# Two-layer trunk: recurrent and attention mixer, squared-ReLU MLP, gated per-layer embedding

A Trainium2 kernel in Tile, and a series of changes to it. Each change is traced through the code, then its result is given.

Weights arrive as 502 units of [128, 2048] that `load` brings in on the sync queue; `split_half` turns each 1024-column half into an F32R pair `hi`/`lo` on ScalarE and VectorE, and `mm3` forms each product with three accumulating matmuls (the product into `v_` writes them out in place). `half` looks two halves ahead through `ahead`, with three slots each for `raw`, `hi` and `lo`. Per layer, `mixer` runs eight groups of two heads (convolution, gated recurrence, latent attention, gates), then `residual`, `mlp` in four chunks and `ple` update `x` in SBUF. `Norm` gathers squares as `x` is updated, or as the latents `r` are formed; `root` and `spread` then turn them into a broadcast scale, which for `x` is `R`, applied after the matmuls. The main loop runs under `tc.manual_schedule()`, and Tile supplies the semaphores and hands out slots by tag.

## The inputs

The reference program's inputs, by name, type and shape:

~~~text
x: float32 [1, 256, 2048]
p: float32 [2, 1, 256, 256]
positions: int32 [1, 256]
g_mix: float32 [2, 2048]
w_in: float32 [2, 2048, 9280]
g_q: float32 [2, 512]
w_qb: float32 [2, 512, 3072]
g_kv: float32 [2, 512]
w_kvb: float32 [2, 512, 4096]
conv_w: float32 [2, 4, 2048]
conv_b: float32 [2, 2048]
w_a: float32 [2, 16, 128, 128]
b_a: float32 [2, 2048]
w_x: float32 [2, 16, 128, 128]
b_x: float32 [2, 2048]
lru_lambda: float32 [2, 2048]
w_out: float32 [2, 2048, 2048]
g_mlp: float32 [2, 2048]
w_up: float32 [2, 2048, 8192]
w_down: float32 [2, 8192, 2048]
g_ple: float32 [2, 2048]
w_ple_gate: float32 [2, 2048, 2048]
w_ple_proj: float32 [2, 256, 2048]
g_final: float32 [2048]
~~~

## The kernel

This version passes the check below.

~~~python
import itertools
import math
from contextlib import ExitStack, nullcontext
from fractions import Fraction
import concourse.bass as bass
import concourse.tile as tile
from concourse import mybir
from concourse._compat import with_exitstack
from concourse.masks import make_causal_mask, make_identity
F32 = mybir.dt.float32
F32R = mybir.dt.float32r
I32 = mybir.dt.int32
AF = mybir.ActivationFunctionType
ALU = mybir.AluOpType
PSUM = bass.MemoryType.PSUM
P = 128
S = 256
D = 2048
KT = D // P
DEPTH = 2
HEADS = 16
GROUPS = HEADS // 2
D_FF = 8192
CHUNKS = D_FF // D
EPS = 1e-6
ROPE_HALF = 32
THETA = 10000.0
SCALE = 192.0 ** -0.5
NEG = -1.0e30
GELU_C = math.sqrt(2.0 / math.pi)
ROUND = 12582912.0
PC = {}
_c = 0
for _n, _w in (
    ("g_mix", 16), ("g_mlp", 16), ("g_ple", 16), ("g_q", 4), ("g_kv", 4),
    ("conv_w", 64), ("conv_b", 16), ("b_a", 16), ("b_x", 16), ("lam", 16),
):
    PC[_n] = (_c, _w)
    _c += _w
NPC = _c
UNITS_PER_LAYER = 4 + 4 + 1 + GROUPS * 10 + 16 + CHUNKS * 32 + 18
_PI = Fraction(
    "3.14159265358979323846264338327950288419716939937510582097494459230781640628620899"
)
def _parts(x, bits, n):
    out = []
    x = Fraction(x)
    for i in range(n):
        if x == 0:
            out.append(0.0)
            continue
        b = bits if i < n - 1 else 24
        m, e = math.frexp(float(x))
        q = Fraction(2) ** (e - b)
        v = Fraction(round(x / q)) * q
        out.append(float(v))
        x -= v
    return out
def _centered(x):
    x = x - math.floor(x)
    return x - 1 if x > Fraction(1, 2) else x
@with_exitstack
def trunk_kernel(ctx: ExitStack, tc: tile.TileContext, xT, pT, pos, par, gfin, invf, wu, out, cfg):
    nc = tc.nc
    const = ctx.enter_context(tc.tile_pool(name="const", bufs=1))
    wraw = ctx.enter_context(tc.tile_pool(name="wraw", bufs=cfg.get("raw", 3)))
    wsp = ctx.enter_context(tc.tile_pool(name="wsp", bufs=cfg.get("sp", 3)))
    tmp = ctx.enter_context(tc.tile_pool(name="tmp", bufs=cfg.get("tmp", 6)))
    att = ctx.enter_context(tc.tile_pool(name="att", bufs=1))
    tiny = ctx.enter_context(tc.tile_pool(name="tiny", bufs=4))
    ps_mm = ctx.enter_context(tc.tile_pool(name="ps_mm", bufs=3, space=PSUM))
    ps_s = ctx.enter_context(tc.tile_pool(name="ps_s", bufs=2, space=PSUM))
    ps_t = ctx.enter_context(tc.tile_pool(name="ps_t", bufs=1, space=PSUM))
    ps_o = ctx.enter_context(tc.tile_pool(name="ps_o", bufs=1, space=PSUM))
    ps_r = ctx.enter_context(tc.tile_pool(name="ps_r", bufs=1, space=PSUM))
    V, A, T, G = nc.vector, nc.scalar, nc.tensor, nc.gpsimd
    def f(ap):
        return ap.bitcast(F32)
    n_units = DEPTH * UNITS_PER_LAYER
    raws, halves = {}, {}
    nxt = {"dma": 0, "half": 0, "unit": 0}
    LA, PD = cfg.get("la", 2), cfg.get("pd", 2)
    def load(i):
        t = wraw.tile([P, 2048], F32, tag="raw", name=f"raw{i}")
        nc.sync.dma_start(out=t, in_=wu[i])
        raws[i] = t
    def split_half(h):
        i, s = divmod(h, 2)
        while nxt["dma"] <= min(i, n_units - 1):
            load(nxt["dma"])
            nxt["dma"] += 1
        src = raws[i][:, s * 1024:(s + 1) * 1024]
        hi = wsp.tile([P, 1024], F32R, tag="hi", name=f"hi{h}")
        lo = wsp.tile([P, 1024], F32R, tag="lo", name=f"lo{h}")
        A.activation(hi, src, AF.Copy)
        V.tensor_tensor(out=lo, in0=src, in1=f(hi), op=ALU.subtract)
        halves[h] = (hi, lo)
        if s == 1:
            raws.pop(i)
    def ahead(h):
        while nxt["half"] <= min(h, 2 * n_units - 1):
            split_half(nxt["half"])
            nxt["half"] += 1
        i = min(h // 2 + PD, n_units - 1)
        while nxt["dma"] <= i:
            load(nxt["dma"])
            nxt["dma"] += 1
    def half(h):
        ahead(h + LA)
        return halves.pop(h)
    def take():
        u = nxt["unit"]
        nxt["unit"] += 1
        return u
    def mm3(o, wh, wl, ah, al, start, stop):
        T.matmul(o, lhsT=wh, rhs=ah, start=start, stop=False)
        T.matmul(o, lhsT=wh, rhs=al, start=False, stop=False)
        T.matmul(o, lhsT=wl, rhs=ah, start=False, stop=stop)
    def mm_unit(o, act):
        u = take()
        for s in range(2):
            hi, lo = half(2 * u + s)
            for kk in range(8):
                k = 8 * s + kk
                c = slice(kk * P, (kk + 1) * P)
                mm3(o, hi[:, c], lo[:, c], act[0][:, k, :], act[1][:, k, :], k == 0, k == 15)
    def dup(r, n=2):
        return r.unsqueeze(1).to_broadcast([P, n, S])
    def wide(t):
        return t.rearrange("p (a s) -> p a s", s=S)
    def t512(name):
        return tmp.tile([P, 512], F32, tag="t", name=name)
    def t256(name):
        return tmp.tile([P, S], F32, tag="h", bufs=cfg.get("tmp2", 4), name=name)
    x = const.tile([P, KT, S], F32, name="x")
    bufA = tuple(const.tile([P, KT, S], F32R, name=n) for n in ("bufA_hi", "bufA_lo"))
    bufB = tuple(const.tile([P, KT, S], F32R, name=n) for n in ("bufB_hi", "bufB_lo"))
    parT = const.tile([P, DEPTH * NPC], F32, name="parT")
    gf = const.tile([P, KT], F32, name="gf")
    nc.sync.dma_start(out=parT, in_=par)
    for q in range(4):
        nc.sync.dma_start(out=x[:, 4 * q:4 * q + 4, :], in_=xT[:, 4 * q:4 * q + 4, :])
        if q == 0:
            load(0)
            nxt["dma"] = 1
    nc.sync.dma_start(out=gf, in_=gfin)
    def param(l, n, i=0, w=1):
        c, _ = PC[n]
        c += l * NPC + i
        return parT[:, c:c + w]
    ident = const.tile([P, P], F32, name="ident")
    make_identity(nc, ident)
    ones = const.tile([P, P], F32, name="ones")
    V.memset(ones, 1.0)
    mask = const.tile([P, S], F32, name="mask")
    V.memset(mask[:, 0:P], 0.0)
    make_causal_mask(nc, mask[:, P:S], NEG)
    perm = const.tile([P, P], F32, name="perm")
    G.memset(perm, 0.0)
    for j in range(4):
        o = -32 if j % 2 == 0 else 32
        G.affine_select(
            out=perm[:, 32 * j:32 * j + 32], in_=perm[:, 32 * j:32 * j + 32],
            compare_op=ALU.not_equal, fill=-1.0 if j % 2 == 0 else 1.0,
            base=-32 * j + o, pattern=[[-1, 32]], channel_multiplier=1,
        )
    ropeC = const.tile([P, S], F32, name="ropeC")
    ropeS = const.tile([P, S], F32, name="ropeS")
    def rope_tables():
        fr = const.tile([P, 1], F32, name="invf")
        nc.sync.dma_start(out=fr, in_=invf)
        slots = []
        for n, tag in enumerate(("xchi", "xclo", "vh", "vl")):
            w = att.tile([P, 512], F32, tag=tag, name=f"rope_w{n}")
            slots += [w[:, 0:S], w[:, S:512]]
        posi, ang, p2, p1, rem, turn, k, k2 = slots
        nc.sync.dma_start(out=posi.bitcast(I32), in_=pos.partition_broadcast(P))
        def rounded(o, src, by):
            V.tensor_scalar(out=o, in0=src, scalar1=by, scalar2=ROUND, op0=ALU.mult, op1=ALU.add)
            V.tensor_scalar(out=o, in0=o, scalar1=ROUND, scalar2=None, op0=ALU.subtract)
        def less(o, src, kk, c):
            V.scalar_tensor_tensor(out=o, in0=kk, scalar=-c, in1=src, op0=ALU.mult, op1=ALU.add)
        V.tensor_copy(ang, posi.bitcast(I32))
        V.tensor_scalar(out=ang, in0=ang, scalar1=fr, scalar2=None, op0=ALU.mult)
        rounded(p2, ang, 2.0 ** -20)
        less(rem, ang, p2, 2.0 ** 20)
        rounded(p1, rem, 2.0 ** -10)
        less(rem, rem, p1, 2.0 ** 10)
        yield
        for n, (p, e) in enumerate(((p2, 20), (p1, 10))):
            c = _parts(_centered(Fraction(2) ** e / (2 * _PI)), 12, 3)
            if n == 0:
                V.tensor_scalar(out=turn, in0=p, scalar1=c[0], scalar2=None, op0=ALU.mult)
            else:
                less(turn, turn, p, -c[0])
            rounded(k, turn, 1.0)
            less(turn, turn, k, 1.0)
            less(turn, turn, p, -c[1])
            less(turn, turn, p, -c[2])
            yield
        rounded(k, turn, 1.0)
        less(turn, turn, k, 1.0)
        c = _parts(2 * _PI, 12, 3)
        rounded(k2, rem, float(1 / (2 * _PI)))
        for v in c:
            less(rem, rem, k2, v)
        less(rem, rem, turn, -float(2 * _PI))
        rounded(k, rem, float(1 / (2 * _PI)))
        for v in c:
            less(rem, rem, k, v)
        yield
        V.tensor_scalar(out=k, in0=rem, scalar1=3.1415925, scalar2=-3.1415925, op0=ALU.min, op1=ALU.max)
        V.tensor_scalar(out=k2, in0=k, scalar1=-1.0, scalar2=None, op0=ALU.mult)
        V.tensor_tensor(out=k2, in0=k, in1=k2, op=ALU.max)
        V.tensor_scalar(out=k2, in0=k2, scalar1=-1.0, scalar2=math.pi / 2, op0=ALU.mult, op1=ALU.add)
        A.activation(ropeS, k, AF.Sin)
        A.activation(ropeC, k2, AF.Sin)
        yield
    cl = const.tile([P, DEPTH, 16], F32, name="cl")
    cl2 = const.tile([P, DEPTH, 16], F32, name="cl2")
    hba = const.tile([P, DEPTH, 16], F32, name="hba")
    hbx = const.tile([P, DEPTH, 16], F32, name="hbx")
    def lru_constants():
        for l in range(DEPTH):
            yield
            work = t512(f"lru_c{l}")
            used = [0]
            def t(n):
                used[0] += 16
                return work[:, used[0] - 16:used[0]]
            lam = param(l, "lam", 0, 16)
            V.tensor_scalar(out=hba[:, l, :], in0=param(l, "b_a", 0, 16), scalar1=0.5, scalar2=None, op0=ALU.mult)
            V.tensor_scalar(out=hbx[:, l, :], in0=param(l, "b_x", 0, 16), scalar1=0.5, scalar2=None, op0=ALU.mult)
            neg, mx, ab, w, d, rd, s, s2 = (t(n) for n in ("neg", "mx", "ab", "w", "d", "rd", "s", "s2"))
            V.tensor_scalar(out=neg, in0=lam, scalar1=-1.0, scalar2=None, op0=ALU.mult)
            V.tensor_tensor(out=ab, in0=lam, in1=neg, op=ALU.max)
            V.tensor_scalar(out=mx, in0=neg, scalar1=0.0, scalar2=None, op0=ALU.max)
            A.activation(w, ab, AF.Exp, scale=-1.0)
            V.tensor_scalar(out=d, in0=w, scalar1=2.0, scalar2=None, op0=ALU.add)
            V.reciprocal(rd, d)
            V.tensor_tensor(out=s, in0=w, in1=rd, op=ALU.mult)
            V.tensor_tensor(out=s2, in0=s, in1=s, op=ALU.mult)
            acc = t("acc")
            V.tensor_scalar(out=acc, in0=s2, scalar1=1.0 / 17, scalar2=1.0 / 15, op0=ALU.mult, op1=ALU.add)
            for n in (13, 11, 9, 7, 5, 3, 1):
                p = t("p")
                V.tensor_tensor(out=p, in0=acc, in1=s2, op=ALU.mult)
                acc = t("acc")
                V.tensor_scalar(out=acc, in0=p, scalar1=1.0 / n, scalar2=None, op0=ALU.add)
            sp = t("sp")
            V.tensor_tensor(out=sp, in0=acc, in1=s, op=ALU.mult)
            sq = t("sq")
            V.scalar_tensor_tensor(out=sq, in0=sp, scalar=2.0, in1=mx, op0=ALU.mult, op1=ALU.add)
            V.tensor_scalar(out=cl[:, l, :], in0=sq, scalar1=-4.0, scalar2=None, op0=ALU.mult)
            V.tensor_scalar(out=cl2[:, l, :], in0=sq, scalar1=-2.0, scalar2=None, op0=ALU.mult)
    class Norm:
        def __init__(self, name, n):
            self.name, self.n, self.acc = name, n, None
        def add(self, src):
            if self.acc is None:
                self.acc = const.tile([P, 512], F32, tag="nacc", bufs=2, name=f"nacc_{self.name}")
                A.activation(self.acc, src, AF.Square)
            else:
                sq = t512(f"sq_{self.name}")
                A.activation(sq, src, AF.Square)
                V.tensor_tensor(out=self.acc, in0=self.acc, in1=sq, op=ALU.add)
        def root(self):
            ms = ps_r.tile([P, 512], F32, tag="r", name=f"ms_{self.name}")
            for j in range(2):
                for h in range(2):
                    c = h * S + j * P
                    T.matmul(ms[:, j:j + 1], lhsT=self.acc[:, c:c + P], rhs=ones[:, 0:1], start=h == 0, stop=h == 1)
            work = tiny.tile([P, 32], F32, tag="nt", bufs=2, name=f"nt_{self.name}")
            used = [0]
            def t(n, d=F32):
                used[0] += 2
                w = work[:, used[0] - 2:used[0]]
                return w if d == F32 else w.bitcast(d)
            v = t("v")
            V.tensor_scalar(out=v, in0=ms[:, 0:2], scalar1=1.0 / self.n, scalar2=EPS, op0=ALU.mult, op1=ALU.add)
            sh = t("sh", I32)
            V.tensor_scalar(out=sh, in0=v.bitcast(I32), scalar1=1, scalar2=None, op0=ALU.logical_shift_right)
            y = t("y0", I32)
            V.tensor_scalar(out=y, in0=sh, scalar1=-1.0, scalar2=float(0x5F3759DF), op0=ALU.mult, op1=ALU.add)
            y = f(y)
            hv = t("hv")
            V.tensor_scalar(out=hv, in0=v, scalar1=-0.5, scalar2=None, op0=ALU.mult)
            for it in range(3):
                a, b, y2 = t(f"a{it}"), t(f"b{it}"), t(f"y{it}")
                V.tensor_tensor(out=a, in0=y, in1=y, op=ALU.mult)
                V.tensor_tensor(out=b, in0=a, in1=hv, op=ALU.mult)
                V.scalar_tensor_tensor(out=y2, in0=b, scalar=1.5, in1=y, op0=ALU.add, op1=ALU.mult)
                y = y2
            self.y = y
        def spread(self):
            rb = ps_r.tile([P, 512], F32, tag="r", name=f"rb_{self.name}")
            for j in range(2):
                dg = tiny.tile([P, P], F32, tag="dg", bufs=2, name=f"dg{j}_{self.name}")
                V.tensor_scalar(out=dg, in0=ident, scalar1=self.y[:, j:j + 1], scalar2=None, op0=ALU.mult)
                T.matmul(rb[:, j * P:(j + 1) * P], lhsT=ones, rhs=dg, start=True, stop=True)
            R = const.tile([P, S], F32, tag="Rc" if self.n < D else "R", name=f"R_{self.name}")
            A.activation(R, rb[:, 0:S], AF.Copy)
            return R
    def scaled_split(dst, t, src, g):
        A.activation(dst[0][:, t, :], src, AF.Copy, scale=g)
        V.scalar_tensor_tensor(out=dst[1][:, t, :], in0=src, scalar=g, in1=f(dst[0][:, t, :]), op0=ALU.mult, op1=ALU.subtract)
    def x_done(pair, dst, l, gname, norm):
        norm.add(x[:, 2 * pair:2 * pair + 2, :].rearrange("p a s -> p (a s)"))
        for t in (2 * pair, 2 * pair + 1):
            if gname is not None:
                scaled_split(dst, t, x[:, t, :], param(l, gname, t))
    PT = tuple(att.tile([P, 512], F32R, name=f"pt_{w}") for w in ("hi", "lo"))
    for w in PT:
        V.memset(f(w[:, 0:P]), 0.0)
    xbuf = att.tile([P, 2, 260], F32, name="xbuf")
    V.memset(xbuf[:, :, 0:4], 0.0)
    setup = itertools.chain(rope_tables(), lru_constants())
    def mixer(l, u, mg, norm):
        R = None
        raw = {}
        nq, nkv = Norm(f"q{l}", 512), Norm(f"kv{l}", 512)
        for which, nn in (("q", nq), ("kv", nkv)):
            for pr in range(2):
                ps = ps_mm.tile([P, 512], F32, tag="mm", name=f"c{which}{pr}_{l}")
                mm_unit(ps[:, 0:S], u)
                if R is None:
                    norm.root()
                mm_unit(ps[:, S:512], u)
                if R is None:
                    R = norm.spread()
                r = att.tile([P, 512], F32, tag={"q": "q", "kv": "k"}[which] + "hl"[pr], name=f"raw{which}{pr}_{l}")
                V.tensor_tensor(out=wide(r), in0=wide(ps), in1=dup(R), op=ALU.mult)
                nn.add(r)
                raw[which, pr] = r
                if l == 0:
                    next(setup, None)
                    next(setup, None)
        cn = {}
        def normed(which, nn, g):
            Rn = nn.spread()
            c = tuple(att.tile([P, 4, S], F32R, name=f"c{which}{w}_{l}", tag=f"c{which}{w}") for w in ("hi", "lo"))
            for pr in range(2):
                v = t512(f"cn{which}{pr}_{l}")
                for t in range(2):
                    V.scalar_tensor_tensor(
                        out=v[:, t * S:(t + 1) * S], in0=raw[which, pr][:, t * S:(t + 1) * S],
                        scalar=param(l, g, 2 * pr + t), in1=Rn, op0=ALU.mult, op1=ALU.mult,
                    )
                h, lo = (w[:, 2 * pr:2 * pr + 2, :].rearrange("p a s -> p (a s)") for w in c)
                A.activation(h, v, AF.Copy)
                V.tensor_tensor(out=lo, in0=v, in1=f(h), op=ALU.subtract)
            cn[which] = c
        ps = ps_mm.tile([P, 512], F32, tag="mm", name=f"kr_{l}")
        mm_unit(ps[:, 0:S], u)
        nkv.root()
        ykr = att.tile([P, S], F32, tag="oT", name=f"ykr_{l}")
        V.tensor_tensor(out=ykr, in0=ps[:, 0:S], in1=R, op=ALU.mult)
        krh, krl = (att.tile([P, S], F32R, name=f"kr{w}_{l}", tag=f"kr{w}") for w in ("hi", "lo"))
        def rotate(y, n, outs, name):
            sw = ps_r.tile([P, 512], F32, tag="r", name=f"sw_{name}")
            T.matmul(sw[:, 0:n * S], lhsT=perm, rhs=y, start=True, stop=True)
            t1 = t256(f"t1_{name}")
            t2 = t256(f"t2_{name}")
            V.tensor_tensor(out=wide(t1), in0=wide(y), in1=dup(ropeC, n), op=ALU.mult)
            V.tensor_tensor(out=wide(t2), in0=wide(sw[:, 0:n * S]), in1=dup(ropeS, n), op=ALU.mult)
            t3 = t256(f"t3_{name}")
            V.tensor_tensor(out=t3, in0=t1, in1=t2, op=ALU.add)
            A.activation(outs[0], t3, AF.Copy)
            V.tensor_tensor(out=outs[1], in0=t3, in1=f(outs[0]), op=ALU.subtract)
        def first_group_extras(step):
            if step == 0:
                normed("kv", nkv, "g_kv")
                nq.root()
                rotate(ykr, 1, (krh, krl), f"k{l}")
            elif step == 1:
                normed("q", nq, "g_q")
        for g in range(GROUPS):
            nm = f"{l}_{g}"
            h0 = 2 * g
            ps = ps_mm.tile([P, 512], F32, tag="mm", name=f"xb_{nm}")
            mm_unit(ps[:, 0:S], u)
            if g == 0:
                first_group_extras(0)
            mm_unit(ps[:, S:512], u)
            if g == 0:
                first_group_extras(1)
            V.tensor_tensor(out=xbuf[:, :, 4:260], in0=wide(ps), in1=dup(R), op=ALU.mult)
            xc = att.tile([P, 512], F32, tag="rec", name=f"xc_{nm}")
            for t in range(2):
                w = [param(l, "conv_w", 16 * j + h0 + t) for j in range(4)]
                a0 = t256(f"cv0{t}_{nm}")
                V.tensor_scalar(out=a0, in0=xbuf[:, t, 4:260], scalar1=w[3], scalar2=param(l, "conv_b", h0 + t), op0=ALU.mult, op1=ALU.add)
                a1 = t256(f"cv1{t}_{nm}")
                V.scalar_tensor_tensor(out=a1, in0=xbuf[:, t, 3:259], scalar=w[2], in1=a0, op0=ALU.mult, op1=ALU.add)
                V.scalar_tensor_tensor(out=a0, in0=xbuf[:, t, 2:258], scalar=w[1], in1=a1, op0=ALU.mult, op1=ALU.add)
                V.scalar_tensor_tensor(out=xc[:, t * S:(t + 1) * S], in0=xbuf[:, t, 1:257], scalar=w[0], in1=a0, op0=ALU.mult, op1=ALU.add)
            xch, xcl = (att.tile([P, 512], F32R, name=f"xc{w}_{nm}", tag=f"xc{w}") for w in ("hi", "lo"))
            A.activation(xch, xc, AF.Copy)
            V.tensor_tensor(out=xcl, in0=xc, in1=f(xch), op=ALU.subtract)
            un = take()
            hi, lo = half(2 * un)
            ps = ps_mm.tile([P, 512], F32, tag="mm", name=f"k_{nm}")
            for t in range(2):
                for k in range(4):
                    c = slice(k * 256 + t * P, k * 256 + (t + 1) * P)
                    mm3(ps[:, t * S:(t + 1) * S], hi[:, c], lo[:, c], cn["kv"][0][:, k, :], cn["kv"][1][:, k, :], k == 0, k == 3)
            kh, kl = (att.tile([P, 512], F32R, name=f"k{w}_{nm}", tag=f"k{w}") for w in ("h", "l"))
            A.activation(kh, ps, AF.Copy)
            V.tensor_tensor(out=kl, in0=ps, in1=f(kh), op=ALU.subtract)
            hi, lo = half(2 * un + 1)
            ps = ps_mm.tile([P, 512], F32, tag="mm", name=f"v_{nm}")
            for j in range(2):
                o = ps[:, j * S:(j + 1) * S]
                for k in range(4):
                    ch, cw = (w[:, k, j * P:(j + 1) * P] for w in cn["kv"])
                    wh, wl = hi[:, k * 256:(k + 1) * 256], lo[:, k * 256:(k + 1) * 256]
                    T.matmul(o, lhsT=ch, rhs=wh, start=k == 0, stop=False)
                    T.matmul(o, lhsT=ch, rhs=wl, start=False, stop=False)
                    T.matmul(o, lhsT=cw, rhs=wh, start=False, stop=k == 3)
            vh, vl = (att.tile([P, 512], F32R, name=f"v{w}_{nm}", tag=f"v{w}") for w in ("h", "l"))
            A.activation(vh, ps, AF.Copy)
            V.tensor_tensor(out=vl, in0=ps, in1=f(vh), op=ALU.subtract)
            un = take()
            hi, lo = half(2 * un)
            ps = ps_mm.tile([P, 512], F32, tag="mm", name=f"q_{nm}")
            for t in range(2):
                for k in range(4):
                    c = slice(k * 256 + t * P, k * 256 + (t + 1) * P)
                    mm3(ps[:, t * S:(t + 1) * S], hi[:, c], lo[:, c], cn["q"][0][:, k, :], cn["q"][1][:, k, :], k == 0, k == 3)
            qh, ql = (att.tile([P, 512], F32R, name=f"q{w}_{nm}", tag=f"q{w}") for w in ("h", "l"))
            A.activation(qh, ps, AF.Copy)
            V.tensor_tensor(out=ql, in0=ps, in1=f(qh), op=ALU.subtract)
            hi, lo = half(2 * un + 1)
            ps = ps_mm.tile([P, 512], F32, tag="mm", name=f"qr_{nm}")
            for k in range(4):
                c = slice(k * P, (k + 1) * P)
                mm3(ps[:, 0:S], hi[:, c], lo[:, c], cn["q"][0][:, k, :], cn["q"][1][:, k, :], k == 0, k == 3)
            yq = t256(f"yq_{nm}")
            A.activation(yq, ps[:, 0:S], AF.Copy)
            tha, thx = t512(f"tha_{nm}"), t512(f"thx_{nm}")
            for t in range(2):
                ps = ps_mm.tile([P, 512], F32, tag="mm", name=f"lru{t}_{nm}")
                sl = slice(t * S, (t + 1) * S)
                for w in range(2):
                    c = slice(512 + (2 * w + t) * P, 512 + (2 * w + t + 1) * P)
                    mm3(ps[:, w * S:(w + 1) * S], hi[:, c], lo[:, c], xch[:, sl], xcl[:, sl], True, True)
                A.activation(tha[:, sl], ps[:, 0:S], AF.Tanh, bias=hba[:, l, h0 + t:h0 + t + 1], scale=0.5)
                A.activation(thx[:, sl], ps[:, S:512], AF.Tanh, bias=hbx[:, l, h0 + t:h0 + t + 1], scale=0.5)
            qrh, qrl = (att.tile([P, S], F32R, name=f"qr{w}_{nm}", tag=f"qr{w}") for w in ("h", "l"))
            rotate(yq, 1, (qrh, qrl), f"q{nm}")
            uu, ee = t512(f"u_{nm}"), t512(f"e_{nm}")
            for t in range(2):
                sl = slice(t * S, (t + 1) * S)
                c, c2 = cl[:, l, h0 + t:h0 + t + 1], cl2[:, l, h0 + t:h0 + t + 1]
                A.activation(uu[:, sl], tha[:, sl], AF.Tanh, bias=c2, scale=c2)
                A.activation(ee[:, sl], tha[:, sl], AF.Exp, bias=c, scale=c)
            am1, zz = ee, t512(f"zz_{nm}")
            V.scalar_tensor_tensor(out=am1, in0=ee, scalar=1.0, in1=uu, op0=ALU.add, op1=ALU.mult)
            V.scalar_tensor_tensor(out=zz, in0=am1, scalar=2.0, in1=am1, op0=ALU.add, op1=ALU.mult)
            A.activation(zz, zz, AF.Sqrt, scale=-0.25)
            V.tensor_scalar(out=am1, in0=am1, scalar1=1.0, scalar2=None, op0=ALU.add)
            V.memset(wide(am1)[:, :, 0:1], 0.0)
            V.scalar_tensor_tensor(out=thx, in0=thx, scalar=1.0, in1=xc, op0=ALU.add, op1=ALU.mult)
            V.tensor_tensor(out=thx, in0=thx, in1=zz, op=ALU.mult)
            hh = att.tile([P, 512], F32, tag="rec", name=f"hh_{nm}")
            V.tensor_tensor_scan(out=hh, data0=am1, data1=thx, initial=0.0, op0=ALU.mult, op1=ALU.add)
            prob, stat = {}, {}
            def scores(t):
                for j in range(2):
                    s = ps_s.tile([P, 512], F32, tag="s", name=f"s{t}{j}_{nm}")
                    o = s[:, 0:S]
                    q = [w[:, t * S + j * P:t * S + (j + 1) * P] for w in (qh, ql)]
                    kk = [w[:, t * S:(t + 1) * S] for w in (kh, kl)]
                    b = 64 * t
                    qr = [w[b:b + 64, j * P:(j + 1) * P] for w in (qrh, qrl)]
                    kr = [w[b:b + 64, :] for w in (krh, krl)]
                    for n, (a, c) in enumerate(((q, kk), (qr, kr))):
                        mm3(o, a[0], a[1], c[0], c[1], n == 0, n == 1)
                    nk = P * (j + 1)
                    sm = t256(f"sm{t}{j}_{nm}")[:, 0:nk]
                    mx = tiny.tile([P, 1], F32, tag="mx", name=f"mx{t}{j}_{nm}")
                    V.tensor_tensor(out=sm, in0=s[:, 0:nk], in1=mask[:, S - nk:S], op=ALU.add)
                    V.tensor_reduce(out=mx, in_=sm, axis=mybir.AxisListType.X, op=ALU.max)
                    nb = tiny.tile([P, 1], F32, tag="nb", name=f"nb{t}{j}_{nm}")
                    V.tensor_scalar(out=nb, in0=mx, scalar1=-SCALE, scalar2=None, op0=ALU.mult)
                    e = att.tile([P, nk], F32, tag=f"p{t}{j}", name=f"p{t}{j}_{nm}")
                    sm_ = tiny.tile([P, 1], F32, tag="sum", name=f"sum{t}{j}_{nm}")
                    A.activation(e, sm, AF.Exp, bias=nb, scale=SCALE, accum_out=sm_)
                    rs = tiny.tile([P, 1], F32, tag="rs", name=f"rs{t}{j}_{nm}")
                    V.reciprocal(rs, sm_)
                    V.tensor_scalar(out=e, in0=e, scalar1=rs, scalar2=None, op0=ALU.mult)
                    prob[t, j] = e
            def turned(t):
                pt = ps_t.tile([P, 512], F32, tag="pt", name=f"pt{t}_{nm}")
                T.transpose(pt[:, 256:384], prob[t, 0], ident)
                T.transpose(pt[:, 384:512], prob[t, 1][:, 0:P], ident)
                T.transpose(pt[:, 128:256], prob[t, 1][:, P:S], ident)
                h, lo = PT
                A.activation(h[:, P:512], pt[:, P:512], AF.Copy)
                V.tensor_tensor(out=lo[:, P:512], in0=pt[:, P:512], in1=f(h[:, P:512]), op=ALU.subtract)
            oT = att.tile([P, 512], F32, tag="oT", name=f"oT_{nm}")
            def values(t):
                o = ps_o.tile([P, 512], F32, tag="o", name=f"o{t}_{nm}")
                h, lo = PT
                for j, c in ((0, slice(S, 512)), (1, slice(0, S))):
                    cc = slice(j * S + t * P, j * S + (t + 1) * P)
                    mm3(o[:, 0:S], vh[:, cc], vl[:, cc], h[:, c], lo[:, c], j == 0, j == 1)
                A.activation(oT[:, t * S:(t + 1) * S], o[:, 0:S], AF.Copy)
            ps = ps_mm.tile([P, 512], F32, tag="mm", name=f"yb_{nm}")
            mm_unit(ps[:, 0:S], u)
            scores(0)
            scores(1)
            mm_unit(ps[:, S:512], u)
            y = t512(f"y_{nm}")
            V.tensor_tensor(out=wide(y), in0=wide(ps), in1=dup(R), op=ALU.mult)
            y2 = t512(f"y2_{nm}")
            A.activation(y2, y, AF.Square)
            V.tensor_scalar(out=y2, in0=y2, scalar1=0.044715, scalar2=1.0, op0=ALU.mult, op1=ALU.add)
            V.tensor_tensor(out=y2, in0=y2, in1=y, op=ALU.mult)
            A.activation(y2, y2, AF.Tanh, scale=GELU_C)
            V.scalar_tensor_tensor(out=y, in0=y2, scalar=1.0, in1=y, op0=ALU.add, op1=ALU.mult)
            V.tensor_tensor(out=hh, in0=hh, in1=y, op=ALU.mult)
            ps = ps_mm.tile([P, 512], F32, tag="mm", name=f"gr_{nm}")
            mm_unit(ps[:, 0:S], u)
            turned(0)
            mm_unit(ps[:, S:512], u)
            values(0)
            turned(1)
            gt = t512(f"gt_{nm}")
            V.tensor_tensor(out=wide(gt), in0=wide(ps), in1=dup(R), op=ALU.mult)
            A.activation(gt, gt, AF.Tanh, scale=0.5)
            V.scalar_tensor_tensor(out=hh, in0=gt, scalar=1.0, in1=hh, op0=ALU.add, op1=ALU.mult)
            ps = ps_mm.tile([P, 512], F32, tag="mm", name=f"ga_{nm}")
            mm_unit(ps[:, 0:S], u)
            values(1)
            mm_unit(ps[:, S:512], u)
            gt = t512(f"at_{nm}")
            V.tensor_tensor(out=wide(gt), in0=wide(ps), in1=dup(R), op=ALU.mult)
            A.activation(gt, gt, AF.Tanh, scale=0.5)
            V.scalar_tensor_tensor(out=gt, in0=gt, scalar=1.0, in1=oT, op0=ALU.add, op1=ALU.mult)
            m = t512(f"m_{nm}")
            V.scalar_tensor_tensor(out=m, in0=hh, scalar=0.5, in1=gt, op0=ALU.mult, op1=ALU.add)
            h, lo = (w[:, h0:h0 + 2, :].rearrange("p a s -> p (a s)") for w in mg)
            A.activation(h, m, AF.Copy, scale=0.5)
            V.scalar_tensor_tensor(out=lo, in0=m, scalar=0.5, in1=f(h), op0=ALU.mult, op1=ALU.subtract)
    def pair_of(buf, p):
        return buf[:, 2 * p:2 * p + 2, :].rearrange("p a s -> p (a s)")
    def residual(src, act, l, gname, dst, norm, name):
        for pr in range(8):
            ps = ps_mm.tile([P, 512], F32, tag="mm", name=f"{name}{pr}")
            mm_unit(ps[:, 0:S], act)
            mm_unit(ps[:, S:512], act)
            xp = pair_of(x, pr)
            V.tensor_tensor(out=xp, in0=ps, in1=xp, op=ALU.add)
            if norm is not None:
                x_done(pr, dst, l, gname, norm)
    def mlp(l, a, hid, norm, nxt_norm, nxt_dst):
        R = None
        for c in range(CHUNKS):
            for pr in range(8):
                nm = f"{l}_{c}_{pr}"
                ps = ps_mm.tile([P, 512], F32, tag="mm", name=f"up{nm}")
                mm_unit(ps[:, 0:S], a)
                if R is None:
                    norm.root()
                mm_unit(ps[:, S:512], a)
                if R is None:
                    R = norm.spread()
                t = t512(f"upr{nm}")
                V.scalar_tensor_tensor(out=wide(t), in0=wide(ps), scalar=0.0, in1=dup(R), op0=ALU.max, op1=ALU.mult)
                sq = t512(f"ups{nm}")
                h, lo = pair_of(hid[0], pr), pair_of(hid[1], pr)
                A.activation(h, t, AF.Square)
                A.activation(sq, t, AF.Square)
                V.tensor_tensor(out=lo, in0=sq, in1=f(h), op=ALU.subtract)
            last = c == CHUNKS - 1
            residual(x, hid, l, "g_ple", nxt_dst, nxt_norm if last else None, f"down{l}_{c}_")
    def ple(l, a, norm, nxt_norm, nxt_dst):
        pr_raw = att.tile([P, 2, S], F32, tag="oT", name=f"praw{l}")
        nc.sync.dma_start(out=pr_raw, in_=pT[l])
        ph, pl = (att.tile([P, 2, S], F32R, name=f"p{w}{l}", tag=f"k{w}") for w in ("h", "l"))
        A.activation(ph, pr_raw, AF.Copy)
        V.tensor_tensor(out=pl, in0=pr_raw, in1=f(ph), op=ALU.subtract)
        R = None
        for pr in range(8):
            nm = f"{l}_{pr}"
            if pr % 4 == 0:
                un = take()
            if pr % 2 == 0:
                hi, lo = half(2 * un + (pr % 4) // 2)
                pps = []
                for e in range(2):
                    pp = ps_s.tile([P, 512], F32, tag="s", name=f"pp{nm}_{e}")
                    for t in range(2):
                        for k in range(2):
                            c = slice((4 * k + 2 * e + t) * P, (4 * k + 2 * e + t + 1) * P)
                            mm3(pp[:, t * S:(t + 1) * S], hi[:, c], lo[:, c], ph[:, k, :], pl[:, k, :], k == 0, k == 1)
                    pps.append(pp)
            pp = pps[pr % 2]
            ps = ps_mm.tile([P, 512], F32, tag="mm", name=f"pg{nm}")
            mm_unit(ps[:, 0:S], a)
            if R is None:
                norm.root()
            mm_unit(ps[:, S:512], a)
            if R is None:
                R = norm.spread()
            t1 = t512(f"pg1{nm}")
            V.tensor_tensor(out=wide(t1), in0=wide(ps), in1=dup(R), op=ALU.mult)
            A.activation(t1, t1, AF.Tanh, scale=0.5)
            V.scalar_tensor_tensor(out=t1, in0=t1, scalar=1.0, in1=pp, op0=ALU.add, op1=ALU.mult)
            xp = pair_of(x, pr)
            V.scalar_tensor_tensor(out=xp, in0=t1, scalar=0.5, in1=xp, op0=ALU.mult, op1=ALU.add)
            x_done(pr, nxt_dst, l + 1, "g_mix" if l + 1 < DEPTH else None, nxt_norm)
    with tc.manual_schedule() if cfg.get("manual", True) else nullcontext():
        n_mix = Norm("mix0", D)
        for pr in range(8):
            x_done(pr, bufA, 0, "g_mix", n_mix)
        for l in range(DEPTH):
            a, b = (bufA, bufB) if l % 2 == 0 else (bufB, bufA)
            mixer(l, a, b, n_mix)
            n_mlp, n_ple, n_mix = Norm(f"mlp{l}", D), Norm(f"ple{l}", D), Norm(f"mix{l + 1}", D)
            residual(x, b, l, "g_mlp", a, n_mlp, f"out{l}_")
            mlp(l, a, b, n_mlp, n_ple, a)
            ple(l, a, n_ple, n_mix, b)
        n_mix.root()
        R = n_mix.spread()
        for t in range(KT):
            o = t256(f"fin{t}")
            V.scalar_tensor_tensor(out=o, in0=x[:, t, :], scalar=gf[:, t:t + 1], in1=R, op0=ALU.mult, op1=ALU.mult)
            nc.sync.dma_start(out=out[:, t, :], in_=o)
def _features(v):
    import numpy as np
    return np.ascontiguousarray(v.reshape(-1, P).T)
def _blocks(w):
    k, c = w.shape
    return w.reshape(k // P, P, c // P, P).transpose(2, 1, 0, 3).reshape(c // P, P, k)
def _rows(w):
    k, c = w.shape
    return w.reshape(k // P, P, c).transpose(1, 0, 2).reshape(P, -1)
def _weight_units(a):
    import numpy as np
    out = np.empty((DEPTH * UNITS_PER_LAYER, P, 2048), np.float32)
    n = 0
    for l in range(DEPTH):
        w = a["w_in"][l]
        cq, ckv, kr = w[:, 0:512], w[:, 512:1024], w[:, 1024:1088]
        xb, yb, ga, gr = (w[:, 1088 + i * D:1088 + (i + 1) * D] for i in range(4))
        out[n:n + 4] = _blocks(cq)
        out[n + 4:n + 8] = _blocks(ckv)
        out[n + 8] = _blocks(np.concatenate([kr, kr], axis=1))[0]
        n += 9
        qb = a["w_qb"][l].reshape(512, HEADS, 192)
        kvb = a["w_kvb"][l].reshape(512, HEADS, 256)
        bl = [_blocks(m) for m in (xb, yb, gr, ga)]
        for g in range(GROUPS):
            h = slice(2 * g, 2 * g + 2)
            out[n:n + 2] = bl[0][h]
            out[n + 2, :, 0:1024] = _rows(kvb[:, h, 0:128].reshape(512, 256))
            out[n + 2, :, 1024:2048] = _rows(kvb[:, h, 128:256].reshape(512, 256))
            out[n + 3, :, 0:1024] = _rows(qb[:, h, 0:128].reshape(512, 256))
            out[n + 3, :, 1024:1536] = _rows(qb[:, h, 128:192].reshape(512, 128))
            out[n + 3, :, 1536:1792] = a["w_a"][l][h].transpose(1, 0, 2).reshape(P, 256)
            out[n + 3, :, 1792:2048] = a["w_x"][l][h].transpose(1, 0, 2).reshape(P, 256)
            for i in range(3):
                out[n + 4 + 2 * i:n + 6 + 2 * i] = bl[i + 1][h]
            n += 10
        out[n:n + 16] = _blocks(a["w_out"][l])
        n += 16
        up, down = _blocks(a["w_up"][l]), a["w_down"][l]
        for c in range(CHUNKS):
            out[n:n + 16] = up[16 * c:16 * c + 16]
            out[n + 16:n + 32] = _blocks(down[c * D:(c + 1) * D])
            n += 32
        gate, proj = _blocks(a["w_ple_gate"][l]), a["w_ple_proj"][l]
        for i in range(2):
            for s in range(2):
                c = i * 1024 + s * 512
                out[n, :, s * 1024:(s + 1) * 1024] = _rows(proj[:, c:c + 512])
            out[n + 1:n + 9] = gate[8 * i:8 * i + 8]
            n += 9
    assert n == len(out)
    return out
CFG = {}
def kernel(**inputs):
    import concourse.bacc as bacc
    import numpy as np
    from concourse.bass_utils import run_bass_kernel_spmd
    a = {k: np.asarray(v) for k, v in inputs.items()}
    par = np.concatenate(
        [
            _features(a[n][l] if n != "lam" else a["lru_lambda"][l])
            for l in range(DEPTH)
            for n in PC
        ],
        axis=1,
    )
    half = np.arange(ROPE_HALF, dtype=np.float64)
    invf = (THETA ** (-half * (2.0 / (2 * ROPE_HALF)))).astype(np.float32)
    arrays = {
        "xT": np.ascontiguousarray(a["x"].reshape(S, KT, P).transpose(2, 1, 0)),
        "pT": np.ascontiguousarray(a["p"].reshape(DEPTH, S, 2, P).transpose(0, 3, 2, 1)),
        "pos": np.ascontiguousarray(a["positions"].reshape(S)),
        "par": np.ascontiguousarray(par),
        "gfin": _features(a["g_final"]),
        "invf": np.tile(invf, 4).reshape(P, 1),
        "wu": _weight_units(a),
    }
    nc = bacc.Bacc("TRN2", target_bir_lowering=False, num_devices=1)
    args = [
        nc.dram_tensor(n, v.shape, mybir.dt.from_np(v.dtype), kind="ExternalInput").ap()
        for n, v in arrays.items()
    ]
    o = nc.dram_tensor("outT", (P, KT, S), F32, kind="ExternalOutput").ap()
    with tile.TileContext(nc) as tc:
        trunk_kernel(tc, *args, o, CFG)
    r = run_bass_kernel_spmd(nc, [arrays], core_ids=[0])
    got = r.results[0]["outT"]
    return np.ascontiguousarray(got.transpose(2, 1, 0)).reshape(1, S, D)
~~~

## The check

Each version is built for the chip and then run in the instruction-level simulator with its race detector on. The run must end, and the outputs must be finite and agree with the reference within bounds. A version can fail by a data race (a PSUM bank conflict among them), a semaphore race, a deadlock, NaN or inf, wrong values, a read of memory that it has not written, or a refusal by the build. The simulator fills memory that was never written with NaN and refuses most reads of bytes that still belong to an earlier tile. Tile gives a tile its slot at its first write; tiles of one tag take their slots in the order in which the code first writes them, while other ready work may be reordered; a deadlock over slots is found when the kernel is built.

## Change 1, to the kernel above

~~~diff
--- before.py
+++ after.py
@@ -385,12 +385,12 @@
             if g == 0:
                 first_group_extras(1)
             V.tensor_tensor(out=xbuf[:, :, 4:260], in0=wide(ps), in1=dup(R), op=ALU.mult)
-            xc = att.tile([P, 512], F32, tag="rec", name=f"xc_{nm}")
+            xc = t512(f"xc_{nm}")
             for t in range(2):
                 w = [param(l, "conv_w", 16 * j + h0 + t) for j in range(4)]
-                a0 = t256(f"cv0{t}_{nm}")
+                a0 = tmp.tile([P, S], F32, tag="t", name=f"cv0{t}_{nm}")
                 V.tensor_scalar(out=a0, in0=xbuf[:, t, 4:260], scalar1=w[3], scalar2=param(l, "conv_b", h0 + t), op0=ALU.mult, op1=ALU.add)
-                a1 = t256(f"cv1{t}_{nm}")
+                a1 = tmp.tile([P, S], F32, tag="t", name=f"cv1{t}_{nm}")
                 V.scalar_tensor_tensor(out=a1, in0=xbuf[:, t, 3:259], scalar=w[2], in1=a0, op0=ALU.mult, op1=ALU.add)
                 V.scalar_tensor_tensor(out=a0, in0=xbuf[:, t, 2:258], scalar=w[1], in1=a1, op0=ALU.mult, op1=ALU.add)
                 V.scalar_tensor_tensor(out=xc[:, t * S:(t + 1) * S], in0=xbuf[:, t, 1:257], scalar=w[0], in1=a0, op0=ALU.mult, op1=ALU.add)
@@ -435,7 +435,7 @@
             for k in range(4):
                 c = slice(k * P, (k + 1) * P)
                 mm3(ps[:, 0:S], hi[:, c], lo[:, c], cn["q"][0][:, k, :], cn["q"][1][:, k, :], k == 0, k == 3)
-            yq = t256(f"yq_{nm}")
+            yq = tmp.tile([P, S], F32, tag="t", name=f"yq_{nm}")
             A.activation(yq, ps[:, 0:S], AF.Copy)
             tha, thx = t512(f"tha_{nm}"), t512(f"thx_{nm}")
             for t in range(2):
@@ -454,16 +454,16 @@
                 c, c2 = cl[:, l, h0 + t:h0 + t + 1], cl2[:, l, h0 + t:h0 + t + 1]
                 A.activation(uu[:, sl], tha[:, sl], AF.Tanh, bias=c2, scale=c2)
                 A.activation(ee[:, sl], tha[:, sl], AF.Exp, bias=c, scale=c)
-            am1, zz = ee, t512(f"zz_{nm}")
+            am1, aa, zz, rt, gx, hh = (t512(f"{n}_{nm}") for n in ("am1", "aa", "zz", "rt", "gx", "hh"))
             V.scalar_tensor_tensor(out=am1, in0=ee, scalar=1.0, in1=uu, op0=ALU.add, op1=ALU.mult)
+            V.tensor_scalar(out=aa, in0=am1, scalar1=1.0, scalar2=None, op0=ALU.add)
             V.scalar_tensor_tensor(out=zz, in0=am1, scalar=2.0, in1=am1, op0=ALU.add, op1=ALU.mult)
-            A.activation(zz, zz, AF.Sqrt, scale=-0.25)
-            V.tensor_scalar(out=am1, in0=am1, scalar1=1.0, scalar2=None, op0=ALU.add)
-            V.memset(wide(am1)[:, :, 0:1], 0.0)
-            V.scalar_tensor_tensor(out=thx, in0=thx, scalar=1.0, in1=xc, op0=ALU.add, op1=ALU.mult)
-            V.tensor_tensor(out=thx, in0=thx, in1=zz, op=ALU.mult)
-            hh = att.tile([P, 512], F32, tag="rec", name=f"hh_{nm}")
-            V.tensor_tensor_scan(out=hh, data0=am1, data1=thx, initial=0.0, op0=ALU.mult, op1=ALU.add)
+            A.activation(rt, zz, AF.Sqrt, scale=-0.25)
+            V.scalar_tensor_tensor(out=gx, in0=thx, scalar=1.0, in1=xc, op0=ALU.add, op1=ALU.mult)
+            bb = t512(f"bb_{nm}")
+            V.tensor_tensor(out=bb, in0=gx, in1=rt, op=ALU.mult)
+            V.memset(wide(aa)[:, :, 0:1], 0.0)
+            V.tensor_tensor_scan(out=hh, data0=aa, data1=bb, initial=0.0, op0=ALU.mult, op1=ALU.add)
             prob, stat = {}, {}
             def scores(t):
                 for j in range(2):
~~~

The change moves `xc`, the convolution temporaries, `yq` and `hh` to tag `"t"` of `tmp`, and gives each step of the recurrence its own tile there. Two things are to be checked: whether every first write under tag `"t"` finds one of six slots freed by work not waiting on it, and whether `tensor_tensor_scan` reads an `aa` whose first columns are already zeroed.

First writes under tag `"t"` in one group, from the convolution to the scan, run `a0`, `a1`, `xc`, `a0`, `a1`, `yq`, `tha`, `thx`, `uu`, `ee`, `am1`, `aa`, `zz`, `rt`, `gx`, `bb`, `hh`. The early `t512` calls take no slot. After the convolution only `xc` stays. At `ee` the tag holds `xc`, `yq`, `tha`, `thx`, `uu`, `ee`: six. `am1` takes the slot of `yq`, read last in `rotate`, or of `tha`, read last by the second `AF.Exp`; both stand before `am1`. Writing `am1` frees `uu` and `ee`, and `zz`, `rt` and `gx` each arrive as a fifth live tile. `bb` is a fourth and `hh` a third. `hh` then shares the tag with at most two of `y`, `y2`, `gt`, `m`. Every slot comes from an earlier line.

`tensor_scalar` writes all of `aa`, the memset of `wide(aa)[:, :, 0:1]` zeroes columns 0 and 256, and then `tensor_tensor_scan` reads it. All three name one tile, so Tile orders write, overwrite and read. The recurrence restarts at both heads. `zz` reads `am1`, which the memset never touches.

Verdict: it passes the check.

Result: the version passed the check.

## Change 2, to the kernel above

~~~diff
--- before.py
+++ after.py
@@ -672,12 +672,14 @@
             out[n + 16:n + 32] = _blocks(down[c * D:(c + 1) * D])
             n += 32
         gate, proj = _blocks(a["w_ple_gate"][l]), a["w_ple_proj"][l]
-        for i in range(2):
-            for s in range(2):
-                c = i * 1024 + s * 512
-                out[n, :, s * 1024:(s + 1) * 1024] = _rows(proj[:, c:c + 512])
-            out[n + 1:n + 9] = gate[8 * i:8 * i + 8]
-            n += 9
+        parts = []
+        for i in range(4):
+            parts.append(_rows(proj[:, 512 * i:512 * (i + 1)]))
+            for w in gate[4 * i:4 * i + 4]:
+                parts += [w[:, 0:1024], w[:, 1024:2048]]
+        for i in range(18):
+            out[n + i] = np.concatenate(parts[2 * i:2 * i + 2], axis=1)
+        n += 18
     assert n == len(out)
     return out
 CFG = {}
~~~

The change repacks the `ple` weights in `wu` on the host, placing each 512-column block of the projection directly before its four gate blocks. Two things are to be checked: whether every half taken by `half(2 * un + (pr % 4) // 2)` and `mm_unit` in `ple` holds the block its matmuls expect, and whether `parts` fills exactly the 18 units by which `n` advances.

Count halves from the first `ple` unit. `take()` at `pr == 0` returns that unit, so the calls `half(2 * un + (pr % 4) // 2)` fetch halves 0 and 1 as the projections for `pr` 0–1 and 2–3. The two `mm_unit` calls of `pr == 0` take the next two units, halves 2 to 5. `parts` now holds the first projection block at half 0, `w[:, 0:1024]` of `gate[0]` at half 1, its `w[:, 1024:2048]` at half 2, and the first half of `gate[1]` at half 3.

So the first `mm_unit` multiplies `act` tiles 0–7 by the rows of `gate[0]` meant for tiles 8–15, and tiles 8–15 by rows of `gate[1]`. At `pr == 2` the `pp` matmuls use a gate half as the projection.

`parts` has 4 × (1 + 8) = 36 entries, which fill 18 units, so `n` and the assert agree. Nothing is unwritten or misshapen. The wrong gates and products are added into `x` through `xp` in both layers, and the output is scaled from `x`.

Verdict: it gives wrong values.

Result: the version gave wrong values.

~~~text
output 0 (1, 256, 2048): relative error 1.733e-01 (under 2e-2 is asked for); farthest at (0, 1, 1825): -5.701485633850098 for -1.0550737380981445
~~~

## Change 3, to the kernel above

~~~diff
--- before.py
+++ after.py
@@ -78,7 +78,7 @@
         return ap.bitcast(F32)
     n_units = DEPTH * UNITS_PER_LAYER
     raws, halves = {}, {}
-    nxt = {"dma": 0, "half": 0, "unit": 0}
+    nxt = {"dma": 0, "half": 0, "used": 0}
     LA, PD = cfg.get("la", 2), cfg.get("pd", 2)
     def load(i):
         t = wraw.tile([P, 2048], F32, tag="raw", name=f"raw{i}")
@@ -105,21 +105,18 @@
         while nxt["dma"] <= i:
             load(nxt["dma"])
             nxt["dma"] += 1
-    def half(h):
+    def half():
+        h = nxt["used"]
+        nxt["used"] += 1
         ahead(h + LA)
         return halves.pop(h)
-    def take():
-        u = nxt["unit"]
-        nxt["unit"] += 1
-        return u
     def mm3(o, wh, wl, ah, al, start, stop):
         T.matmul(o, lhsT=wh, rhs=ah, start=start, stop=False)
         T.matmul(o, lhsT=wh, rhs=al, start=False, stop=False)
         T.matmul(o, lhsT=wl, rhs=ah, start=False, stop=stop)
     def mm_unit(o, act):
-        u = take()
         for s in range(2):
-            hi, lo = half(2 * u + s)
+            hi, lo = half()
             for kk in range(8):
                 k = 8 * s + kk
                 c = slice(kk * P, (kk + 1) * P)
@@ -397,8 +394,7 @@
             xch, xcl = (att.tile([P, 512], F32R, name=f"xc{w}_{nm}", tag=f"xc{w}") for w in ("hi", "lo"))
             A.activation(xch, xc, AF.Copy)
             V.tensor_tensor(out=xcl, in0=xc, in1=f(xch), op=ALU.subtract)
-            un = take()
-            hi, lo = half(2 * un)
+            hi, lo = half()
             ps = ps_mm.tile([P, 512], F32, tag="mm", name=f"k_{nm}")
             for t in range(2):
                 for k in range(4):
@@ -407,7 +403,7 @@
             kh, kl = (att.tile([P, 512], F32R, name=f"k{w}_{nm}", tag=f"k{w}") for w in ("h", "l"))
             A.activation(kh, ps, AF.Copy)
             V.tensor_tensor(out=kl, in0=ps, in1=f(kh), op=ALU.subtract)
-            hi, lo = half(2 * un + 1)
+            hi, lo = half()
             ps = ps_mm.tile([P, 512], F32, tag="mm", name=f"v_{nm}")
             for j in range(2):
                 o = ps[:, j * S:(j + 1) * S]
@@ -420,8 +416,7 @@
             vh, vl = (att.tile([P, 512], F32R, name=f"v{w}_{nm}", tag=f"v{w}") for w in ("h", "l"))
             A.activation(vh, ps, AF.Copy)
             V.tensor_tensor(out=vl, in0=ps, in1=f(vh), op=ALU.subtract)
-            un = take()
-            hi, lo = half(2 * un)
+            hi, lo = half()
             ps = ps_mm.tile([P, 512], F32, tag="mm", name=f"q_{nm}")
             for t in range(2):
                 for k in range(4):
@@ -430,7 +425,7 @@
             qh, ql = (att.tile([P, 512], F32R, name=f"q{w}_{nm}", tag=f"q{w}") for w in ("h", "l"))
             A.activation(qh, ps, AF.Copy)
             V.tensor_tensor(out=ql, in0=ps, in1=f(qh), op=ALU.subtract)
-            hi, lo = half(2 * un + 1)
+            hi, lo = half()
             ps = ps_mm.tile([P, 512], F32, tag="mm", name=f"qr_{nm}")
             for k in range(4):
                 c = slice(k * P, (k + 1) * P)
@@ -584,10 +579,8 @@
         R = None
         for pr in range(8):
             nm = f"{l}_{pr}"
-            if pr % 4 == 0:
-                un = take()
             if pr % 2 == 0:
-                hi, lo = half(2 * un + (pr % 4) // 2)
+                hi, lo = half()
                 pps = []
                 for e in range(2):
                     pp = ps_s.tile([P, 512], F32, tag="s", name=f"pp{nm}_{e}")
~~~

The change drops `take()` and unit numbers, so that `half()` hands out weight halves by a running count, `nxt["used"]`. Two things are to be checked: whether the order in which `ple` calls `half()` is the order in which `_weight_units` lays out projection and gate halves, and whether every other section consumes both halves of each unit in stored order.

In `ple`, `half()` is called once at each even `pr`, then `mm_unit` calls it twice for each of four units before the next even `pr`. The kernel therefore expects one projection half followed by eight gate halves, four times. `_weight_units` still writes, counted from the first `ple` unit, projection at halves 0 and 1, `gate[0]` to `gate[7]` at 2–17, projection at 18 and 19, and gates at 20–35.

Half 0 is right. The first `mm_unit` then draws halves 1 and 2: a projection block stands in for rows 0–1023 of `gate[0]`, and those rows are multiplied with `act` tiles 8–15. At `pr == 2` the count is at half 9, the second half of `gate[3]`, used as the projection.

Elsewhere `mm_unit` takes both halves of a unit in turn. `k_` and `v_` share the third unit of a group, `q_` and `qr_` the fourth, all in stored order. `ple` draws 4 + 32 = 36 halves, so the next layer starts aligned. The damage enters `x` through `xp` in `ple` and reaches the output.

Verdict: it gives wrong values.

Result: the version gave wrong values.

~~~text
output 0 (1, 256, 2048): relative error 1.726e-01 (under 2e-2 is asked for); farthest at (0, 1, 1825): -6.0254435539245605 for -1.0550737380981445
~~~

## Change 4, to the kernel above

~~~diff
--- before.py
+++ after.py
@@ -576,7 +576,7 @@
             last = c == CHUNKS - 1
             residual(x, hid, l, "g_ple", nxt_dst, nxt_norm if last else None, f"down{l}_{c}_")
     def ple(l, a, norm, nxt_norm, nxt_dst):
-        pr_raw = att.tile([P, 2, S], F32, tag="oT", name=f"praw{l}")
+        pr_raw = tmp.tile([P, 2, S], F32, tag="t", name=f"praw{l}")
         nc.sync.dma_start(out=pr_raw, in_=pT[l])
         ph, pl = (att.tile([P, 2, S], F32R, name=f"p{w}{l}", tag=f"k{w}") for w in ("h", "l"))
         A.activation(ph, pr_raw, AF.Copy)
@@ -588,15 +588,11 @@
                 un = take()
             if pr % 2 == 0:
                 hi, lo = half(2 * un + (pr % 4) // 2)
-                pps = []
-                for e in range(2):
-                    pp = ps_s.tile([P, 512], F32, tag="s", name=f"pp{nm}_{e}")
-                    for t in range(2):
-                        for k in range(2):
-                            c = slice((4 * k + 2 * e + t) * P, (4 * k + 2 * e + t + 1) * P)
-                            mm3(pp[:, t * S:(t + 1) * S], hi[:, c], lo[:, c], ph[:, k, :], pl[:, k, :], k == 0, k == 1)
-                    pps.append(pp)
-            pp = pps[pr % 2]
+            pp = ps_s.tile([P, 512], F32, tag="s", name=f"pp{nm}")
+            for t in range(2):
+                for k in range(2):
+                    c = slice(k * 512 + ((pr % 2) * 2 + t) * P, k * 512 + ((pr % 2) * 2 + t + 1) * P)
+                    mm3(pp[:, t * S:(t + 1) * S], hi[:, c], lo[:, c], ph[:, k, :], pl[:, k, :], k == 0, k == 1)
             ps = ps_mm.tile([P, 512], F32, tag="mm", name=f"pg{nm}")
             mm_unit(ps[:, 0:S], a)
             if R is None:
@@ -606,10 +602,12 @@
                 R = norm.spread()
             t1 = t512(f"pg1{nm}")
             V.tensor_tensor(out=wide(t1), in0=wide(ps), in1=dup(R), op=ALU.mult)
-            A.activation(t1, t1, AF.Tanh, scale=0.5)
-            V.scalar_tensor_tensor(out=t1, in0=t1, scalar=1.0, in1=pp, op0=ALU.add, op1=ALU.mult)
+            th = t512(f"pg2{nm}")
+            A.activation(th, t1, AF.Tanh, scale=0.5)
+            m = t512(f"pg3{nm}")
+            V.scalar_tensor_tensor(out=m, in0=th, scalar=1.0, in1=pp, op0=ALU.add, op1=ALU.mult)
             xp = pair_of(x, pr)
-            V.scalar_tensor_tensor(out=xp, in0=t1, scalar=0.5, in1=xp, op0=ALU.mult, op1=ALU.add)
+            V.scalar_tensor_tensor(out=xp, in0=m, scalar=0.5, in1=xp, op0=ALU.mult, op1=ALU.add)
             x_done(pr, nxt_dst, l + 1, "g_mix" if l + 1 < DEPTH else None, nxt_norm)
     with tc.manual_schedule() if cfg.get("manual", True) else nullcontext():
         n_mix = Norm("mix0", D)
@@ -625,7 +623,7 @@
         n_mix.root()
         R = n_mix.spread()
         for t in range(KT):
-            o = t256(f"fin{t}")
+            o = tmp.tile([P, S], F32, tag="t", name=f"fin{t}")
             V.scalar_tensor_tensor(out=o, in0=x[:, t, :], scalar=gf[:, t:t + 1], in1=R, op0=ALU.mult, op1=ALU.mult)
             nc.sync.dma_start(out=out[:, t, :], in_=o)
 def _features(v):
~~~

The change computes one `pp` per `pr` in `ple`, and moves `pr_raw`, the gate temporaries and the final output tiles to separate tiles of tag `"t"`. Two things are to be checked: whether the three `hi`/`lo` slots let `split_half` proceed while a projection half stays live until the odd `pr`, and whether first writes under tag `"t"` always find a slot.

Count halves from the first `ple` unit. Half 0 is read by the `pp` matmuls of `pr` 0 and again of `pr` 1. Half 1, already split by the look-ahead, is first read at `pr` 2. During `pr` 0 they hold two of three `hi` and `lo` slots, and halves 2 to 6 pass singly through the third. Fetching half 5 in the second `mm_unit` calls `ahead` for half 7, before `norm.spread()`. Half 6 then has the third slot, and its matmuls belong to `pr` 1.

By its name, `tc.manual_schedule()` leaves the order as written, and the Trainium skill's PSUM page says ScalarE and VectorE queues are strict FIFO. The `A.activation` for half 7 lacks a `hi` slot; its `lo` subtraction waits for that `hi`; `dg` queues behind the subtraction; the `rb` matmuls need `dg`; the `pp` matmuls of `pr` 1, which would release half 0, queue behind `rb`. The circle is closed.

Tag `"t"` is not at fault: `pr_raw` ends with `ph` and `pl`, `t1`, `th`, `m` and `sq` make four, and each final `o` ends with its own store.

Verdict: it deadlocks.

Result: the version deadlocked.

~~~text
DeadlockException: Deadlock detected!
Tile raw239_16240 (needed by I-16241, InstDMACopy from kernel.py::85) is waiting for a slot of tag 'raw' of pool 'wraw' (bufs=3); all of that tag's slots are held by raw236_16045, raw237_16069, raw238_16146.
Tile hi473_16172 (needed by I-16174, InstActivation from kernel.py::95) is waiting for a slot of tag 'hi' of pool 'wsp' (bufs=3); all of that tag's slots are held by hi466_15969, hi467_15999, hi472_16142.
If the tiles on a line above must be live at the same time, raise bufs= for their tag or give some of them another tag.
  line 712, in kernel: with tile.TileContext(nc) as tc:
~~~

## Change 5, to the kernel above

~~~diff
--- before.py
+++ after.py
@@ -588,15 +588,11 @@
                 un = take()
             if pr % 2 == 0:
                 hi, lo = half(2 * un + (pr % 4) // 2)
-                pps = []
-                for e in range(2):
-                    pp = ps_s.tile([P, 512], F32, tag="s", name=f"pp{nm}_{e}")
-                    for t in range(2):
-                        for k in range(2):
-                            c = slice((4 * k + 2 * e + t) * P, (4 * k + 2 * e + t + 1) * P)
-                            mm3(pp[:, t * S:(t + 1) * S], hi[:, c], lo[:, c], ph[:, k, :], pl[:, k, :], k == 0, k == 1)
-                    pps.append(pp)
-            pp = pps[pr % 2]
+            pp = ps_s.tile([P, 512], F32, tag="s", name=f"pp{nm}")
+            for t in range(2):
+                for k in range(2):
+                    c = slice(k * 512 + ((pr % 2) * 2 + t) * P, k * 512 + ((pr % 2) * 2 + t + 1) * P)
+                    mm3(pp[:, t * S:(t + 1) * S], hi[:, c], lo[:, c], ph[:, k, :], pl[:, k, :], k == 0, k == 1)
             ps = ps_mm.tile([P, 512], F32, tag="mm", name=f"pg{nm}")
             mm_unit(ps[:, 0:S], a)
             if R is None:
~~~

The change computes one `pp` tile per `pr` in `ple`, where the kernel computed two at each even `pr`. Two things are to be checked: whether the column slice `c` selects the same projection blocks for each `pr`, and whether `split_half`, looking ahead through `norm.spread()`, can get `hi`/`lo` slots while the projection half is held for the odd `pr`.

The slice starts at `k * 512 + ((pr % 2) * 2 + t) * P`, which is `(4 * k + 2 * e + t) * P` with `e` equal to `pr % 2`. Each `pr` therefore gets the same projection blocks and sums.

The reads move, though. Counted from the first `ple` unit, half 0 must now survive until the `pp` matmuls of `pr` 1, and half 1, split by look-ahead, until `pr` 3. One `hi` slot of three is left for gate halves. In `pr` 0, halves 2 to 5 pass through it, then half 6 takes it for `pr` 1. Fetching half 5 has already written the split of half 7 ahead of `norm.spread()`.

Its `A.activation` finds the `hi` slots held by halves 0, 1 and 6. On VectorE the matching `lo` subtraction waits for that `hi`, and `dg` stands behind it. On TensorE `rb` waits for `dg`. `tc.manual_schedule()` keeps the matmuls in the order written, so the `pp` matmuls that would free half 0 cannot pass `rb`. With half 7 unsplit, its `raw` tile stays held too, and further loads stop.

Verdict: it deadlocks.

Result: the version deadlocked.

~~~text
DeadlockException: Deadlock detected!
Tile raw239_16238 (needed by I-16239, InstDMACopy from kernel.py::85) is waiting for a slot of tag 'raw' of pool 'wraw' (bufs=3); all of that tag's slots are held by raw236_16045, raw237_16069, raw238_16146.
Tile hi473_16172 (needed by I-16174, InstActivation from kernel.py::95) is waiting for a slot of tag 'hi' of pool 'wsp' (bufs=3); all of that tag's slots are held by hi466_15969, hi467_15999, hi472_16142.
If the tiles on a line above must be live at the same time, raise bufs= for their tag or give some of them another tag.
  line 710, in kernel: with tile.TileContext(nc) as tc:
~~~

## Change 6, to the kernel above

~~~diff
--- before.py
+++ after.py
@@ -78,7 +78,7 @@
         return ap.bitcast(F32)
     n_units = DEPTH * UNITS_PER_LAYER
     raws, halves = {}, {}
-    nxt = {"dma": 0, "half": 0, "unit": 0}
+    nxt = {"dma": 0, "half": 0, "used": 0}
     LA, PD = cfg.get("la", 2), cfg.get("pd", 2)
     def load(i):
         t = wraw.tile([P, 2048], F32, tag="raw", name=f"raw{i}")
@@ -105,21 +105,18 @@
         while nxt["dma"] <= i:
             load(nxt["dma"])
             nxt["dma"] += 1
-    def half(h):
+    def half():
+        h = nxt["used"]
+        nxt["used"] += 1
         ahead(h + LA)
         return halves.pop(h)
-    def take():
-        u = nxt["unit"]
-        nxt["unit"] += 1
-        return u
     def mm3(o, wh, wl, ah, al, start, stop):
         T.matmul(o, lhsT=wh, rhs=ah, start=start, stop=False)
         T.matmul(o, lhsT=wh, rhs=al, start=False, stop=False)
         T.matmul(o, lhsT=wl, rhs=ah, start=False, stop=stop)
     def mm_unit(o, act):
-        u = take()
         for s in range(2):
-            hi, lo = half(2 * u + s)
+            hi, lo = half()
             for kk in range(8):
                 k = 8 * s + kk
                 c = slice(kk * P, (kk + 1) * P)
@@ -397,8 +394,7 @@
             xch, xcl = (att.tile([P, 512], F32R, name=f"xc{w}_{nm}", tag=f"xc{w}") for w in ("hi", "lo"))
             A.activation(xch, xc, AF.Copy)
             V.tensor_tensor(out=xcl, in0=xc, in1=f(xch), op=ALU.subtract)
-            un = take()
-            hi, lo = half(2 * un)
+            hi, lo = half()
             ps = ps_mm.tile([P, 512], F32, tag="mm", name=f"k_{nm}")
             for t in range(2):
                 for k in range(4):
@@ -407,7 +403,7 @@
             kh, kl = (att.tile([P, 512], F32R, name=f"k{w}_{nm}", tag=f"k{w}") for w in ("h", "l"))
             A.activation(kh, ps, AF.Copy)
             V.tensor_tensor(out=kl, in0=ps, in1=f(kh), op=ALU.subtract)
-            hi, lo = half(2 * un + 1)
+            hi, lo = half()
             ps = ps_mm.tile([P, 512], F32, tag="mm", name=f"v_{nm}")
             for j in range(2):
                 o = ps[:, j * S:(j + 1) * S]
@@ -420,8 +416,7 @@
             vh, vl = (att.tile([P, 512], F32R, name=f"v{w}_{nm}", tag=f"v{w}") for w in ("h", "l"))
             A.activation(vh, ps, AF.Copy)
             V.tensor_tensor(out=vl, in0=ps, in1=f(vh), op=ALU.subtract)
-            un = take()
-            hi, lo = half(2 * un)
+            hi, lo = half()
             ps = ps_mm.tile([P, 512], F32, tag="mm", name=f"q_{nm}")
             for t in range(2):
                 for k in range(4):
@@ -430,7 +425,7 @@
             qh, ql = (att.tile([P, 512], F32R, name=f"q{w}_{nm}", tag=f"q{w}") for w in ("h", "l"))
             A.activation(qh, ps, AF.Copy)
             V.tensor_tensor(out=ql, in0=ps, in1=f(qh), op=ALU.subtract)
-            hi, lo = half(2 * un + 1)
+            hi, lo = half()
             ps = ps_mm.tile([P, 512], F32, tag="mm", name=f"qr_{nm}")
             for k in range(4):
                 c = slice(k * P, (k + 1) * P)
@@ -584,10 +579,8 @@
         R = None
         for pr in range(8):
             nm = f"{l}_{pr}"
-            if pr % 4 == 0:
-                un = take()
             if pr % 2 == 0:
-                hi, lo = half(2 * un + (pr % 4) // 2)
+                hi, lo = half()
                 pps = []
                 for e in range(2):
                     pp = ps_s.tile([P, 512], F32, tag="s", name=f"pp{nm}_{e}")
@@ -672,12 +665,14 @@
             out[n + 16:n + 32] = _blocks(down[c * D:(c + 1) * D])
             n += 32
         gate, proj = _blocks(a["w_ple_gate"][l]), a["w_ple_proj"][l]
-        for i in range(2):
-            for s in range(2):
-                c = i * 1024 + s * 512
-                out[n, :, s * 1024:(s + 1) * 1024] = _rows(proj[:, c:c + 512])
-            out[n + 1:n + 9] = gate[8 * i:8 * i + 8]
-            n += 9
+        parts = []
+        for i in range(4):
+            parts.append(_rows(proj[:, 512 * i:512 * (i + 1)]))
+            for w in gate[4 * i:4 * i + 4]:
+                parts += [w[:, 0:1024], w[:, 1024:2048]]
+        for i in range(18):
+            out[n + i] = np.concatenate(parts[2 * i:2 * i + 2], axis=1)
+        n += 18
     assert n == len(out)
     return out
 CFG = {}
~~~

The change makes `half()` hand out weight halves by a running count and repacks the `ple` weights on the host as a projection half followed by eight gate halves. Two things are to be checked: whether the order of `half()` calls in `ple` matches `parts` half for half, and whether `raws` and the `hi`/`lo` slots serve units whose halves go to different matmul groups.

At each even `pr`, `ple` calls `half()` once, then the `mm_unit` calls of that `pr` and the next draw eight halves. Pass i of `parts` holds `proj[:, 512 * i:512 * (i + 1)]`, then both halves of `gate[4 * i]` to `gate[4 * i + 3]`. For `pr` = 2i and 2i+1 the gate blocks are 2·`pr` and 2·`pr`+1, the same four, and the projection's four 128-column blocks are picked by `2 * e + t`. Four passes of nine make 36 halves, or 18 units, so layer 1 begins at half 502. The other sections already drew halves in ascending order.

`split_half` keys `halves` by half and pops `raws` only at `s == 1`, so a unit may serve both a projection and a gate. When half h is fetched, the split of h+2 needs a slot. Halves h and h+1 hold two, and h−1 holds the third, whose matmuls stand earlier in the code. For raws, fetching half 2u loads unit u+3 only after half 2u+1 has been split, which releases unit u. Every wait points to an earlier line.

Verdict: it passes the check.

Result: the version passed the check.
